# A change to a kernel

A Trainium2 kernel in Tile. Each change is traced through the code before it is run; then its result is given, and at the end why.

## The inputs

From the reference program:

~~~python
D_MODEL = 1024
BATCH = 1
SEQ = 256
DEPTH = 2
N_META = 16
NORM_EPS = 1e-6
ATTN_HEAD_DIM = 64
ATTN_HEADS = D_MODEL // ATTN_HEAD_DIM
ATTN_KV_HEADS = ATTN_HEADS // 8
ATTN_GROUPS = ATTN_HEADS // ATTN_KV_HEADS
ATTN_WIDTH = ATTN_HEADS * ATTN_HEAD_DIM
ATTN_KV_WIDTH = ATTN_KV_HEADS * ATTN_HEAD_DIM
ATTN_IN = 2 * ATTN_WIDTH + 2 * ATTN_KV_WIDTH
WINDOW = 128
ATTN_BLOCK = 128
DN_HEAD_DIM_K = 128
DN_HEAD_DIM_V = 128
DN_K_HEADS = D_MODEL // DN_HEAD_DIM_K
DN_V_HEADS = 2 * DN_K_HEADS
DN_KEY_WIDTH = DN_K_HEADS * DN_HEAD_DIM_K
DN_VALUE_WIDTH = DN_V_HEADS * DN_HEAD_DIM_V
DN_CONV = 4
DN_CHUNK = 64
DN_CONV_WIDTH = 2 * DN_KEY_WIDTH + DN_VALUE_WIDTH
DN_IN = DN_CONV_WIDTH + DN_VALUE_WIDTH + 2 * DN_V_HEADS
N_ATTN_LAYERS = (DEPTH + 1) // 2
N_DN_LAYERS = DEPTH // 2
DEPTH_2 = 1
BLOCK = 128
HEAD_DIM = 64
A_HEADS = D_MODEL // 256
A_V_DIM = 2 * HEAD_DIM
A_WIDTH = A_HEADS * A_V_DIM
B_HEADS = D_MODEL // 128
B_KV_HEADS = max(1, B_HEADS // 4)
EPS = 1e-6
def setup_inputs(seed=0):
    out = dict(first_inputs(seed))
    for name, value in second_inputs(seed + 1).items():
        if name != "x":
            out[name + "_2"] = value
    return out
def setup_inputs(seed=0):
    import zlib
    import numpy as np
    out = dict(_drawn_inputs(seed))
    spreads = {}
    factors = {'attn_norm_w': 8.0,
     'attn_q_norm_w': 8.0,
     'attn_k_norm_w': 8.0,
     'attn_sinks': 55.12,
     'dn_norm_w': 5.325,
     'dn_o_norm_w': 32.525,
     'norm_mix_2': 11.847,
     'lambda_q1_2': 200.0,
     'lambda_k1_2': 3.212,
     'lambda_q2_2': 21.84,
     'subln_gain_2': 200.0,
     'sink_logits_2': 64.0,
     'norm_ffn_2': 19.686,
     'norm_final_2': 23.005,
     'lambda_k2_2': 8.0}
    for name, (base, spread) in spreads.items():
        noise = np.random.default_rng([zlib.crc32(name.encode()), seed]).standard_normal(out[name].shape)
        drawn = base * np.exp(spread * noise) if base else spread * noise
        out[name] = __import__('jax').numpy.asarray(drawn.astype(out[name].dtype))
    for name, factor in factors.items():
        out[name] = (out[name] * factor).astype(out[name].dtype)
    return out
~~~

## The kernel

This version passes the check below. Parts that the changes do not touch are left out, as marked.

~~~python
import contextlib
import numpy as np
import concourse.bacc as bacc
import concourse.bass as bass
import concourse.tile as tile
from concourse import mybir
from concourse.bass_utils import run_bass_kernel_spmd
F32 = mybir.dt.float32
F32R = mybir.dt.float32r
AF = mybir.ActivationFunctionType
ALU = mybir.AluOpType
AX = mybir.AxisListType
D = 1024
KT = D // 128
NM = 16
S = 256
T = NM + S
# ... lines 18 to 24 left out
BIG = 1e30
# ... lines 26 to 28 left out
C_ATTN, C_DN, C_MIX, C_FFN = 0, 8, 16, 24
# ... lines 30 to 35 left out
class View:
# ... lines 37 to 58 left out
    def rearrange(self, *a, **k):
        return self._more(lambda x: x.rearrange(*a, **k))
    def bitcast(self, d):
        return View(self.tile, self.box, self.dims, self.steps + ((lambda x: x.bitcast(d)),), self.plain)
    def unsqueeze(self, d):
        return self._more(lambda x: x.unsqueeze(d))
# ... lines 65 to 105 left out
class Plan:
    def __init__(self, tc, sbuf, psum, slots):
        self.tc, self.nc, self.sbuf, self.psum, self.slots = tc, tc.nc, sbuf, psum, slots
        self.ops = []
# ... lines 110 to 116 left out
    def tile(self, shape, dtype=F32, tag=None, space="sbuf"):
        t = VTile(shape, dtype, tag, space, None)
        return View(t, tuple((0, s) for s in shape), tuple(range(len(shape))))
    def bank(self, tag):
        return self.tile([128, 512], F32, tag, "psum")
# ... lines 122 to 171 left out
    def mm(self, out, w, x, start=True, stop=True, after=(), n=None, fast=False, loose=False):
        m, n = out.parts, n or out.free
        passes = 1 if fast else 4
        kw = dict(start=start, stop=stop)
        if loose:
            kw["skip_group_check"] = True
        return self._rec("pe", "tensor", "matmul", (out, w, x), kw,
                         passes * max(m, n) / 2.4 + 3, [w, x], [out], after=after,
                         cols=passes * n * w.parts / 128)
# ... lines 181 to 186 left out
    def tr(self, out, src, ident):
        return self._rec("pe", "tensor", "transpose", (out, src, ident), {},
                         2 * max(out.free, src.parts) / 2.4 + 3, [src, ident], [out],
                         cols=2 * out.free * src.parts / 128)
    def act(self, out, src, func, bias=None, scale=None, accum=None, n=None, after=()):
        kw = dict(func=func)
        reads, writes = [src], [out]
        dur = 51 if isinstance(src, View) and src.tile.space == "psum" else 93
        if bias is not None:
            kw["bias"] = bias
            reads.append(bias)
            dur += 93 * isinstance(bias, View)
        if scale is not None:
            kw["scale"] = scale
            reads.append(scale)
            dur += 93 * isinstance(scale, View)
        if accum is not None:
            kw["accum_out"] = accum
            writes.append(accum)
            dur += 93
        return self._rec("act", "scalar", "activation", (out, src), kw,
                         dur + (n or out.free) / 1.2, reads, writes, table=TABLES.get(func), after=after)
# ... lines 209 to 214 left out
    def tt(self, out, a, b, op, n=None, eng="dve"):
        return self._dve("tensor_tensor", (out, a, b), dict(op=op), n or out.free, [a, b], [out], eng=eng)
# ... lines 217 to 233 left out
    def copy(self, out, a, n=None):
        return self._dve("tensor_copy", (out, a), {}, n or out.free, [a], [out], 2.0)
    def memset(self, out, v, eng="pool"):
        if eng == "pool":
            return self._rec("pool", "gpsimd", "memset", (out, v), {}, 100 + out.free / 0.96, [], [out])
        return self._rec("dve", "vector", "memset", (out, v), {}, 69 + out.free / 1.92, [], [out])
    def dma(self, out, src, nbytes, q="sync", slow=1.0, after=()):
        eng = {"sync": "sp", "scalar": "act", "gpsimd": "pool"}[q]
        dur = {"sp": 450.0, "act": 457.0, "pool": 1040.0}[eng]
        return self._rec(eng, q, "dma_start", (out, src), {}, dur, [src], [out],
                         xfer=slow * nbytes / 360.0, after=after)
# ... lines 245 to 381 left out
                            t.mem = pool.tile(list(t.shape), t.dtype, tag=t.tag, name=t.tag,
                                              bufs=self.slots[t.tag])
                r = o.emit()
                if TRACE is not None:
                    TRACE[getattr(getattr(r, "ins", r), "name", "?")] = (o, _)
# ... lines 387 to 393 stand in the diff
LAST = 4
TILED = {"b": 0, "d": 0}
RUSH = {}
WARM = 1
FIRST = 2
LEAD = 15
SHIFT = {"P": -10, "R": 10, "b": -20, "d": 60, "m": 60, "r": -20, "s": 40, "w": 20, "y": -40, "z": -30}
DVE_A = (0, 2, 4, 6)
# ... lines 402 to 404 left out
class Net:
# ... lines 406 to 413 left out
    def constants(self):
        p, a = self.p, self.a
        self.vec = self.const("vec", [128, N_VEC])
        p.dma(self.vec[:, 0:C_CONV], a["vec"][:, 0:C_CONV], 512 * C_CONV, "scalar")
        self.ident = self.const("ident", [128, 128])
        p.dma(self.ident, a["ident"], 65536, "gpsimd")
        p.dma(self.vec[:, C_CONV:], a["vec"][:, C_CONV:], 512 * (N_VEC - C_CONV), "gpsimd")
        self.pad = [self.const(f"pad{i}", [128, 256]) for i in range(4)]
        self.ones_d = self.const("ones_d", [128, 128])
        p.memset(self.ones_d, -0.5 / D)
        self.ones_h = self.const("ones_h", [128, 128])
        p.memset(self.ones_h, -0.5 / 128)
        self.eps = self.const("eps", [128, 4])
        p.memset(self.eps[:, 0:1], EPS)
# ... lines 428 to 434 stand in the diff
        p.memset(self.bd[64:128, 64:128], -0.5)
        for t in self.pad:
            p.memset(t, 0.0)
    def col(self, c):
        return self.vec[:, c:c + 1]
    def unit(self, src, n=1024):
# ... lines 441 to 444 left out
        for c in range(0, n, step):
            p.dma(raw[:, c:c + step], src[:, c:c + step], 512 * step)
# ... lines 447 to 468 left out
    def mm3(self, ps, wh, wl, xh, xl, first, last, after=(), loose=False):
        p = self.p
        f = p.mm(ps, wh, xh, first, False, fast=True, after=after, loose=loose)
        p.mm(ps, wh, xl, False, False, fast=True, loose=loose)
        p.mm(ps, wl, xh, False, last, fast=True, loose=loose)
        return f
    def project(self, src, x, t0=0, m=128, tag="mm", kt=KT):
        xh, xl = x
        cut = self.unit(src, kt * m)
        n = xh.box[2][1] - t0
        ps = self.p.bank(tag)[0:m, 0:n]
        for k in range(kt):
            self.mm3(ps, *cut(k * m, m), xh[:, k, t0:t0 + n], xl[:, k, t0:t0 + n],
# ... lines 482 to 515 left out
    def warm(self, func, after=()):
        self.p.act(self.p.tile([128, 4], F32, "sm")[:, 0:1], self.eps[:, 2:3], func, after=after)
    def rms(self, h, n, late=0, dve=(), tiled=False, bank="aux"):
        p = self.p
        ps = p.bank(bank)[:, 0:n]
# ... lines 521 to 537 left out
        if tiled:
            part = p.tile([128, T], F32, "sq")[:, 0:n]
            p.act(part, ps, AF.Copy, scale=-1.0)
# ... lines 541 to 543 left out
        rstd = p.tile([128, T], F32, "rstd")[:, 0:n]
        p.act(rstd, ps, AF.Abs_reciprocal_sqrt, scale=-2.0, bias=self.eps[:, 0:1])
        self.newton(rstd, ps, -0.5 * EPS, rstd)
        return rstd
    def rms_in(self, h, wcol, n=T, rush=0, **how):
# ... lines 549 to 552 left out
        for k in range(KT):
            p.act(xh[:, k, :], h[:, k, :], AF.Identity, scale=self.col(wcol + k))
            p.stt(xl[:, k, :], h[:, k, :], self.col(wcol + k), xh[:, k, :].bitcast(F32),
                  ALU.mult, ALU.subtract)
        rstd = self.rms(h, n, **how)
        p.late += rush
        return (xh, xl), rstd
# ... lines 560 to 574 left out
    def attention(self, h):
# ... lines 576 to 578 left out
        x, rstd = self.rms_in(h, C_ATTN, dve=DVE_A)
        def head_norm(ps, raw, ss):
            p.tt(raw, ps, rstd, ALU.mult)
# ... lines 582 to 585 left out
            p.act(ss, s, AF.Copy)
        kT = p.tile([128, T], F32, "c")
        kss = p.tile([128, T], F32, "c")
        kr = p.tile([128, T], F32, "c")
        head_norm(self.project(a["w_a"][:, 0], x), kT, kss)
# ... lines 591 to 612 stand in the diff
        qr = p.tile([128, 8, T], F32, "U")
        for g in range(2):
            gs = slice(4 * g, 4 * g + 4)
            for j in range(4 * g, 4 * g + 4):
                head_norm(self.project(a["w_a"][:, 2 + j], x), qT[:, j, :], qss[:, j, :])
            if g == 0:
                p.act(kr, kss, AF.Abs_reciprocal_sqrt, scale=-2.0 / 64, bias=self.eps[:, 0:1])
                p.ts(kss, kss, 1.0 / 64, ALU.mult)
                self.newton(kr, kss, -0.5 * EPS, kr)
                keys = p.stt(kT, kT, self.col(C_KN), kr, ALU.mult, ALU.mult)
                for e in range(2):
                    es, os_ = slice(64 * e, 64 * e + 64), slice(64 - 64 * e, 128 - 64 * e)
                    p.act(kh[es, e, :], kT[es], AF.Copy)
                    p.tt(kl[es, e, :], kT[es], kh[es, e, :].bitcast(F32), ALU.subtract)
                    for t in (kh, kl):
                        p.dma(t[os_, e, :], t[es, e, :], 64 * 4 * T, "gpsimd")
            p.act(qr[:, gs, :], qss[:, gs, :], AF.Abs_reciprocal_sqrt, scale=-2.0, bias=self.eps[:, 1:2])
            for j in range(4 * g, 4 * g + 4):
                self.newton(qr[:, j, :], qss[:, j, :], -32 * EPS, qr[:, j, :])
                p.stt(qT[:, j, :], qT[:, j, :], self.col(C_QN), qr[:, j, :], ALU.mult, ALU.mult)
# ... lines 633 to 637 left out
        def gate(j):
            half = p.tile([128, T], F32, "c")
            p.stt(half, self.project(a["w_a"][:, 10 + j], x), 0.5, rstd, ALU.mult, ALU.mult)
            p.act(sg[:, j, :], half, AF.Tanh)
            p.stt(sg[:, j, :], sg[:, j, :], 1.0, half, ALU.add, ALU.mult)
# ... lines 643 to 655 stand in the diff
            sm = p.tile([128, 4], F32, "sm")[:, 0:2]
            sink = self.vec[:, C_SINKM:C_SINKM + 2]
            wide = [128, 2, NM]
            p.red(m, t, ALU.max)
            p.tt(m, m, sink, ALU.max)
            p.tt(t, t, m.unsqueeze(2).to_broadcast(wide), ALU.subtract)
            p.tt(e0, sink, m, ALU.subtract)
            p.act(t, t, AF.Exp)
            p.act(e0, e0, AF.Exp)
            p.red(sm, t, ALU.add)
            p.tt(sm, sm, e0, ALU.add)
            p.recip(sm, sm)
            p.tt(t, t, sm.unsqueeze(2).to_broadcast(wide), ALU.mult)
# ... lines 669 to 680 stand in the diff
            p.dma(bias, a["bias_a"][:, j], 128 * 832 * 4, after=(keys,))
            m = p.tile([128, 4], F32, "sm")
            PP = p.tile([128, 2, 2, T], F32, "sys")
            wide = (144, T)
            for e in range(2):
                es = slice(64 * e, 64 * e + 64)
                os_ = slice(64 - 64 * e, 128 - 64 * e)
                q2 = p.tile([128, 256], F32R, "oh")
                p.act(q2[es], qT[es, j, NM:T], AF.Copy)
                p.tt(q2[os_], qT[es, j, NM:T], q2[es].bitcast(F32), ALU.subtract)
                sps, after = p.bank("aux"), ()
                for c0, w in ((0, 144), (144, T)):
                    q = q2[:, 0:128] if w == 144 else q2[:, 128:256]
                    p.mm(sps[:, c0:c0 + w], q, kh[:, e, 0:w], True, False, fast=True, after=after)
                    after = (p.mm(sps[:, c0:c0 + w], q, kl[:, e, 0:w], False, True, fast=True),)
                for b, c in enumerate((slice(0, 144), slice(144, 416))):
                    q = 2 * e + b
                    p.ttr(PP[:, e, b, 0:wide[b]], sps[:, c], bias[:, e, c], ALU.add, ALU.max,
# ... lines 699 to 701 left out
            pT = p.tile([128, 2, 384], F32, "M")
            pm = p.tile([128, 2, 2, NM], F32, "bv0")
            p.tt(pm, PP[:, :, :, 0:NM].rearrange("p e b k -> p b e k"),
                 sm.rearrange("p (e b) -> p b e", e=2).unsqueeze(3).to_broadcast([128, 2, 2, NM]),
                 ALU.mult, n=64)
            for e in range(2):
# ... lines 708 to 711 left out
                for i, (b, c0) in enumerate(((0, 16), (1, 16), (1, 144))):
                    p.tr(tps[:, i * 128:i * 128 + 128], PP[:, e, b, c0:c0 + 128], self.ident)
                p.act(pT[:, e, :], tps[:, 0:384], AF.Copy)
            tps = p.bank("aux")
            p.tr(tps[0:64, 0:128], pm.rearrange("p b e k -> p (b e k)"), self.ident)
            pM = self.pad[j % 2][:, 0:128]
            p.act(pM[0:64], tps[0:64, 0:128], AF.Copy)
            ops = p.bank("aux")
            first = p.mm(ops[:, 0:128], VM[:, 0, :], pM, True, False, loose=True)
            p.mm(ops[:, 128:256], VM[:, 1, :], pM, False, False, after=(first,), loose=True)
            with p.together():
                for i in range(2):
                    for e in range(2):
                        ec = slice(64 * e, 64 * e + 64)
                        p.mm(ops[ec, 128 * i:256], V[:, i, ec], pT[:, e, 256 * i:256 + 128 * i], False, i == 1, loose=True)
            p.act(osb[:, j, :], ops[:, 0:256], AF.Copy)
# ... lines 728 to 748 left out
    def deltanet(self, h):
        p, a = self.p, self.a
        keep = self.spill(h, T)
        mask = p.tile([128, 128], F32, "mask")
        p.dma(mask, a["mask"], 65536, "gpsimd")
        triu = p.tile([128, 128], F32, "mask")
        p.dma(triu, a["triu"], 65536, "gpsimd")
        x, rstd = self.rms_in(h, C_DN, tiled=TILED.get('b', True), rush=RUSH.get('b', 0))
        def conv(ps, ch, out, t0):
            n, t1 = T - t0, T - ps.box[1][1]
            cb = p.tile([128, T + 4], F32, "c")
            if t0 < 3:
                p.memset(cb[:, 0:3], 0.0)
            p.tt(cb[:, 3 + t1:3 + T], ps, rstd[:, t1:T], ALU.mult)
            acc = p.tile([128, T], F32, "c")[:, 0:n]
            tap = lambda i: self.col(C_CONV + 32 * i + ch)
            p.act(acc, cb[:, 3 + t0:3 + T], AF.Identity, scale=tap(3))
            for i in (2, 1, 0):
                p.stt(acc, cb[:, i + t0:i + T], tap(i), acc, ALU.mult, ALU.add)
            p.act(out, acc, AF.Silu)
        one = self.eps[:, 3:4]
        tok = lambda: p.tile([128, 2, 16], F32, "tok")
        tok0 = lambda: p.tile([16, 16], F32, "tok")
        def square_sums(src, group, t0):
            ps = p.bank("aux")
            for i, j in enumerate(group):
                sq = p.tile([128, T], F32, "sq")
                p.act(sq[:, t0:T], src[:, j, :], AF.Square)
                for n in range(2):
                    p.mm(ps[:, 4 * n + i:4 * n + i + 1], sq[:, NM + 128 * n:NM + 128 * n + 128], one)
                if t0 == 0:
                    p.mm(ps[0:NM, 8 + i:9 + i], sq[:, 0:NM], one)
            return ps
        def rsqrt_small(ss, c, shape, scale):
            r = p.tile(shape, F32, "tok")
            r2 = p.tile(shape, F32, "tok")
            p.act(r, ss, AF.Abs_reciprocal_sqrt, scale=-2.0, bias=c)
            p.tt(r2, r, r, ALU.mult)
            p.stt(r2, ss, scale, r2, ALU.add, ALU.mult)
            p.stt(r, r2, 1.5, r, ALU.add, ALU.mult)
            return r
        def by_head(r, n=None):
            if n is None:
                return r.unsqueeze(2).to_broadcast([16, 8, 2])
            return r[:, n, :].unsqueeze(2).to_broadcast([128, 8, 2])
        def heads2(t, n=None):
# ... lines 795 to 803 stand in the diff
        nbt, nbg = tok(), tok()
        gb = [p.tile([128, 8, T], F32, "U") for _ in range(2)]
        dec = [p.tile([128, 16, 128], F32, "U") for _ in range(2)]
        dec0 = p.tile([16, 16, NM], F32, "m0")
        kT = p.tile([128, 8, T], F32, "U")
        qT = p.tile([128, 8, S], F32, "U")
        ssk = p.tile([128, 2, 8], F32, "tok")
        ssk0 = p.tile([16, 8], F32, "tok")
        ssq = p.tile([128, 2, 8], F32, "tok")
        bsys = p.tile([128, 32], F32, "bsys")
        AT = [p.tile([128, 16, 128], F32, "U") for _ in range(2)]
        U = AT
        U0 = p.tile([128, 4, 128], F32, "u0")
        T64 = p.tile([128, 2, 16, 64], F32, "U")
        sz = [p.tile([128, 16, 128], F32, "U") for _ in range(2)]
        rt = p.tile([128, 2], F32, "tok")
# ... lines 820 to 827 stand in the diff
            return gb[h // 8][:, h % 8, c]
        def gates():
            w = p.tile([128, 1024], F32, "raw")[:, 0:256]
            p.dma(w, a["w_ba"], 131072)
            ps = p.bank("mm")[:, 0:T]
# ... lines 833 to 840 left out
            p.tt(rows, ps, rstd, ALU.mult)
            fold = p.tile([128, 32], F32, "fold")
            for q in range(4):
                rs = slice(32 * q, 32 * q + 32)
                p.copy(fold[rs], self.ident[rs, rs])
            ps = p.bank("aux")
# ... lines 847 to 857 stand in the diff
            y, u, ln, d = t3(), t3(), t3(), t3()
            bc = lambda c: self.vec[:, c:c + 16].unsqueeze(1).to_broadcast([128, 3, 16])
            p.tt(g, ba[:, :, 16:32], bc(C_DT), ALU.add, n=48)
            p.act(y, g, AF.Abs)
            p.act(y, y, AF.Exp, scale=-1.0)
# ... lines 863 to 869 left out
            p.ts(g, g, 0.0, ALU.max)
            p.tt(g, g, ln, ALU.add)
            ea = p.tile([128, 16], F32, "tok")
            p.act(ea, self.vec[:, C_ALOG:C_ALOG + 16], AF.Exp)
            p.stt(g, g, -1.0, ea.unsqueeze(1).to_broadcast([128, 3, 16]), ALU.mult, ALU.mult, n=48)
# ... lines 875 to 887 stand in the diff
            for i in range(2):
                src = scr_g[8 * i:8 * i + 8, :]
                p.dma(gb[i], View(src.tile, src.box, src.dims, src.steps + (
                    lambda x: x.unsqueeze(0).to_broadcast([128, 8, T]),), False), 128 * 8 * T * 4, "sync")
            p.act(eg, gc, AF.Exp)
            for i in range(2):
                hs = slice(8 * i, 8 * i + 8)
                p.tt(elg[:, hs], gb[i][:, :, 143], gc[:, 0, hs], ALU.subtract)
                p.tt(elg0[:, hs], gb[i][0:16, :, 15], gc0[:, hs], ALU.subtract)
                p.act(egl[:, hs], gb[i][:, :, 143], AF.Exp, n=8)
            p.act(elg, elg, AF.Exp)
            p.act(elg0, elg0, AF.Exp)
        def decays(i):
            n, hs = i // 4, range(4 * (i % 4), 4 * (i % 4) + 4)
            for h_ in hs:
                p.stt(dec[n][:, h_, :], gbh(h_, slice(NM + 128 * n, NM + 128 * n + 128)),
                      gc[:, n, h_:h_ + 1], mask, ALU.subtract, ALU.min)
            v = dec[n][:, hs[0]:hs[0] + 4, :]
            p.act(v, v, AF.Exp)
        def meta_decays():
            for i in range(2):
                hs = slice(8 * i, 8 * i + 8)
                p.tt(dec0[:, hs, :], gb[i][0:16, :, 0:NM],
                     gc0[:, hs].unsqueeze(2).to_broadcast([16, 8, NM]), ALU.subtract)
            p.tt(dec0, dec0, mask[0:16, 0:16].unsqueeze(1).to_broadcast([16, 16, NM]), ALU.min)
            p.act(dec0, dec0, AF.Exp)
        def key(j):
            conv(self.project(a["w_b"][:, j], x), 8 + j, kT[:, j, :], 0)
            if j % 4 == 3:
                gs = slice(j - 3, j + 1)
                ps = square_sums(kT, range(j - 3, j + 1), 0)
                p.act(ssk[:, :, gs], ps[:, 0:8].rearrange("p (n j) -> p n j", n=2), AF.Copy, n=8)
                p.act(ssk0[:, gs], ps[0:NM, 8:12], AF.Copy)
        def query(j):
            conv(self.project(a["w_b"][:, 8 + j], x, NM - 4), j, qT[:, j, :], NM)
            if j % 4 == 3:
                gs = slice(j - 3, j + 1)
                ps = square_sums(qT, range(j - 3, j + 1), NM)
                p.act(ssq[:, :, gs], ps[:, 0:8].rearrange("p (n j) -> p n j", n=2), AF.Copy, n=8)
            if j == 7:
                p.ts(ssq, ssq, 128 * EPS, ALU.mult, -64 * EPS * EPS, ALU.add)
# ... lines 929 to 943 stand in the diff
            for n in range(2):
                p.dma(bsys[64 * n:64 * n + 64], scr_b[n].rearrange("h (b c) -> (h b) c", c=32), 8192, "sync")
            p.ts(nbt, br, -1.0, ALU.mult)
            p.tt(nbg, eg, nbt, ALU.mult)
            p.tt(heads2(elg), heads2(elg), by_head(rk, 0), ALU.mult, n=16)
            p.tt(heads2(elg0), heads2(elg0), by_head(rk0), ALU.mult, n=16)
        def solve(sys, be, u, n, m):
            p.stt(sys, sys, -1.0, be.unsqueeze(1).to_broadcast([m, n, n]), ALU.mult, ALU.mult)
# ... lines 952 to 954 left out
            for s in range(n - 1):
                w = n - 1 - s
                tmp = p.tile([128, 256], F32, "tmp")[0:m, 0:(s + 1) * w].rearrange("p (i c) -> p i c", c=w)
                p.tt(tmp, u[:, 0:s + 1, s].unsqueeze(2).to_broadcast([m, s + 1, w]),
                     sys[:, s, s + 1:n].unsqueeze(1).to_broadcast([m, s + 1, w]), ALU.mult, n=(s + 1) * w)
                p.tt(u[:, 0:s + 1, s + 1:n], u[:, 0:s + 1, s + 1:n], tmp, ALU.add)
        def meta_system():
            rk, rk0 = done["rk"], done["rk0"]
            at0 = p.tile([16, 16, NM], F32, "m0")
            ps0 = p.bank("aux")
            for j in range(8):
                p.mm(ps0[0:16, 16 * j:16 * j + 16], kT[:, j, 0:NM], kT[:, j, 0:NM])
            p.tt(at0.rearrange("s (j e) c -> s j e c", e=2),
                 ps0[0:16, 0:128].rearrange("s (j c) -> s j c", c=16).unsqueeze(2).to_broadcast([16, 8, 2, 16]),
                 dec0.rearrange("s (j e) c -> s j e c", e=2), ALU.mult, n=256)
            p.tt(at0.rearrange("s (j e) c -> s j e c", e=2), at0.rearrange("s (j e) c -> s j e c", e=2),
                 rk0.unsqueeze(2).unsqueeze(3).to_broadcast([16, 8, 2, 16]), ALU.mult, n=256)
            scr_m = p.tile([16, 16, 16], F32, None, "dram")
            p.dma(scr_m.rearrange("h s c -> s h c"), at0, 16384, "sync", 8.0)
            sys0 = p.tile([16, 16, 16], F32, "m0")
            u0s = p.tile([16, 16, 16], F32, "m0")
            p.dma(sys0, scr_m, 16384, "sync")
            solve(sys0, brow[:, 0:NM], u0s, 16, 16)
            scr_n = p.tile([16, 16, 16], F32, None, "dram")
            p.copy(sys0, u0s.rearrange("p i c -> p c i"), n=256)
            p.dma(scr_n, sys0, 16384, "sync")
            for q in range(4):
                v = scr_n.rearrange("(g q) c i -> q c g i", q=4)[q]
                p.dma(U0[32 * q:32 * q + 16, :, 32 * q:32 * q + 16], v, 4096, "sync", 8.0)
        scr_a = p.tile([2, 16, 4, 32, 32], F32, None, "dram")
        def system(i):
            rk = done["rk"]
            n, j = i // 8, i % 8
            c = slice(NM + 128 * n, NM + 128 * n + 128)
            ps = p.bank("aux")[:, 0:128]
            p.mm(ps, kT[:, j, c], kT[:, j, c])
            p.stt(AT[n][:, 2 * j:2 * j + 2, :], ps.unsqueeze(1).to_broadcast([128, 2, 128]),
                  rk[:, n, j:j + 1], dec[n][:, 2 * j:2 * j + 2, :], ALU.mult, ALU.mult)
            if j == 7:
                for b in range(4):
                    q = slice(32 * b, 32 * b + 32)
                    p.dma(scr_a[n, :, b].rearrange("h s c -> s h c"), AT[n][q, :, q], 65536, "sync", 2.0)
        def inverses():
            sysb = p.tile([128, 32, 32], F32, "sys")
            us = p.tile([128, 32, 32], F32, "sys")
            p.dma(sysb, scr_a.rearrange("n h b s c -> (n h b) s c"), 524288, "sync")
            solve(sysb, bsys, us, 32, 128)
            scr_u = p.tile([2, 16, 4, 32, 32], F32, None, "dram")
            p.dma(scr_u.rearrange("n h b s c -> (n h b) s c"), us, 524288, "sync")
            ts_ = sysb
            p.copy(ts_, us.rearrange("p i c -> p c i"))
            scr_t = p.tile([2, 16, 4, 32, 32], F32, None, "dram")
            p.dma(scr_t.rearrange("n h b s c -> (n h b) s c"), ts_, 524288, "sync")
            p.memset(T64, 0.0)
            for n in range(2):
                for b in range(4):
                    q = slice(32 * b, 32 * b + 32)
                    p.dma(U[n][q, :, q], scr_u[n, :, b].rearrange("h s c -> s h c"), 65536, "sync", 2.0)
                    if b < 3:
                        o = slice(32, 64) if b == 1 else slice(0, 32)
                        p.dma(T64[q, n, :, o], scr_t[n, :, b].rearrange("h s c -> s h c"), 65536, "sync", 2.0)
        def weights(j):
            rk = done["rk"]
            for n in range(2):
                ps = p.bank("aux")[:, 0:128]
                p.mm(ps, kT[:, j, NM + 128 * n:NM + 128 * n + 128], qT[:, j, 128 * n:128 * n + 128])
                v = dec[n][:, 2 * j:2 * j + 2, :]
                p.stt(v, ps.unsqueeze(1).to_broadcast([128, 2, 128]), rk[:, n, j:j + 1], v,
                      ALU.mult, ALU.mult)
# ... lines 1024 to 1037 stand in the diff
        def values(j):
            bv = p.tile([128, 2, 2, 128], F32, "bv")
            bv0 = self.pad[2 + j % 2]
            for e in range(2):
                h_ = 2 * j + e
                vT = p.tile([128, T], F32, "c")
                conv(self.project(a["w_b"][:, 16 + h_], x), 16 + h_, vT, 0)
                ps = p.bank("aux")
                for n in range(2):
                    p.tr(ps[:, 128 * n:128 * n + 128], vT[:, NM + 128 * n:NM + 128 * n + 128], self.ident)
                p.tr(ps[0:NM, 256:384], vT[:, 0:NM], self.ident)
                for n in range(2):
                    p.act(bv[:, n, e, :], ps[:, 128 * n:128 * n + 128], AF.Copy, scale=bt[:, n, h_:h_ + 1])
                q = 32 * (h_ % 4)
                p.act(bv0[q:q + NM, 128 * e:128 * e + 128], ps[0:NM, 256:384], AF.Copy, scale=bt0[:, h_:h_ + 1])
            return bv, bv0
        def gate(g_):
            acc = [p.bank("mm") for _ in range(2)]
            for kk in range(0, KT, 2):
                cut = self.unit(a["w_bz"][:, g_, kk // 2])
                for k in (kk, kk + 1):
                    hi, lo = cut(512 * (k - kk), 512)
                    for n in range(2):
                        c = slice(NM + 128 * n, NM + 128 * n + 128)
# ... lines 1062 to 1064 left out
            for n in range(2):
                p.act(sz[n][:, 4 * g_:4 * g_ + 4, :].rearrange("p h d -> p (h d)"), acc[n], AF.Silu,
                      scale=rt[:, n:n + 1], n=512)
        def merge(n):
            X = p.tile([128, 16, 32], F32, "x1")
            for b in (0, 2):
                lo_, hi_ = slice(32 * b, 32 * b + 32), slice(32 * b + 32, 32 * b + 64)
                bk = p.bank("aux")
                with p.together():
                    for h_ in range(16):
                        p.mm(bk[hi_, 32 * h_:32 * h_ + 32], AT[n][lo_, h_, hi_], T64[lo_, n, h_, 0:32])
                p.tt(X[hi_], bk[hi_, :].rearrange("p (h i) -> p h i", i=32),
                     nbt[hi_, n, :].unsqueeze(2).to_broadcast([32, 16, 32]), ALU.mult, n=512)
                bk = p.bank("aux")
                with p.together():
                    for h_ in range(16):
                        p.mm(bk[lo_, 32 * h_:32 * h_ + 32], X[hi_, h_, :], U[n][hi_, h_, hi_])
                p.act(U[n][lo_, :, hi_], bk[lo_, :].rearrange("p (h i) -> p h i", i=32), AF.Copy, n=512)
                if b == 0:
                    bk = p.bank("aux")
                    with p.together():
                        for h_ in range(16):
                            p.mm(bk[hi_, 32 * h_:32 * h_ + 32], U[n][hi_, h_, hi_], X[hi_, h_, :])
                    p.act(T64[hi_, n, :, 0:32], bk[hi_, :].rearrange("p (h i) -> p h i", i=32), AF.Copy, n=512)
            lo_, hi_ = slice(0, 64), slice(64, 128)
            for g_ in range(2):
                hs = slice(8 * g_, 8 * g_ + 8)
                X2 = p.tile([128, 8, 64], F32, "M")
                bk = p.bank("aux")
                with p.together():
                    for i in range(8):
                        h_ = 8 * g_ + i
                        p.mm(bk[hi_, 64 * i:64 * i + 64], AT[n][lo_, h_, hi_], T64[lo_, n, h_, :])
# ... lines 1098 to 1100 left out
                with p.together():
                    for i in range(8):
                        h_ = 8 * g_ + i
                        p.mm(bk[lo_, 64 * i:64 * i + 64], X2[hi_, i, :], U[n][hi_, h_, hi_])
                p.act(U[n][lo_, hs, hi_], bk[lo_, :].rearrange("p (h i) -> p h i", i=64), AF.Copy, n=512)
        def heads(j, bv, bv0, ot, ss):
# ... lines 1107 to 1110 left out
            for n in range(2):
# ... lines 1112 to 1115 left out
                for e in range(2):
                    h_ = 2 * j + e
# ... lines 1118 to 1121 left out
                o1 = p.tile([128, 2, 128], F32, "o1")
                for e in range(2):
                    h_ = 2 * j + e
# ... lines 1125 to 1141 left out
                if n == 0:
# ... lines 1143 to 1145 left out
                    for e in range(2):
                        ec = slice(128 * e, 128 * e + 128)
                        h_ = 2 * j + e
# ... lines 1149 to 1151 left out
        def output(j):
# ... lines 1153 to 1159 left out
            g_ = j // 2
# ... lines 1161 to 1165 left out
            for i in range(4):
                for n in range(2):
                    v = sz[n][:, 4 * g_ + i, :]
# ... lines 1169 to 1171 left out
        steps = {"b": (1, gates), "d": (8, decays), "e": (1, meta_decays), "k": (8, key), "r": (1, key_norms), "x": (1, meta_system), "a": (16, system), "y": (1, inverses),
                 "q": (8, query), "w": (8, weights), "t": (8, tokens), "z": (4, gate), "m": (2, merge),
                 "s": (1, first_states), "v": (8, value), "h": (8, output)}
# ... lines 1175 to 1181 left out
        def lhs(k):
            ps = p.bank("aux")[:, 0:S]
            for n in range(2):
                p.tr(ps[:, 128 * n:128 * n + 128], sz[n][:, k, :], self.ident)
            xh = p.tile([128, S], F32R, "oh")
            xl = p.tile([128, S], F32R, "oh")
            p.act(xh, ps, AF.Identity, scale=self.col(C_ON))
# ... lines 1189 to 1192 left out
        for m, ps in enumerate(self.project_k(a["w_bo"], 16, lhs)):
            p.tt(hout[:, m, NM:T], ps, res[:, m, :], ALU.add)
        return hout
    def second_mixer(self, h):
        p, a = self.p, self.a
        keep = self.spill(h[:, :, NM:T], S)
        x, rstd = self.rms_in(h, C_MIX, tiled=TILED.get('c', True), rush=RUSH.get('c', 0))
        rq = rstd[:, NM:T]
        kh, kl = [[p.tile([128, w, 2, T], F32R, "U") for w in (4, 1)] for _ in range(2)]
        qs = [p.tile([128, 8, S], F32R, "U") for _ in range(2)]
        def key(i, t):
            k = p.tile([128, T], F32, "c")
            p.tt(k, self.project(a["w_c"][:, t], x), rstd, ALU.mult)
            g = i // 4
            for e in range(2):
                es = slice(64 * e, 64 * e + 64)
                hi, lo = kh[g][es, i % 4, e, :], kl[g][es, i % 4, e, :]
                p.act(hi, k[es], AF.Copy)
                p.tt(lo, k[es], hi.bitcast(F32), ALU.subtract)
            if i >= 3:
                for e in range(2):
                    es, os_ = slice(64 * e, 64 * e + 64), slice(64 - 64 * e, 128 - 64 * e)
                    for t_ in (kh[g], kl[g]):
                        p.dma(t_[os_, :, e, :], t_[es, :, e, :], 64 * 4 * T * t_.box[1][1], "gpsimd")
        for i in range(4):
            key(i, i)
        V = p.tile([128, 2, 5, 128], F32, "U")
        V0 = p.tile([128, 5, 128], F32, "ktok")
        p.memset(V0, 0.0)
        key(4, 8)
        for i, t in enumerate((4, 5, 6, 7, 9)):
            vT = p.tile([128, T], F32, "c")
            p.tt(vT, self.project(a["w_c"][:, t], x), rstd, ALU.mult)
            ps = p.bank("aux")
            for n, (t0, w) in enumerate(KEY_TILES):
# ... lines 1228 to 1242 stand in the diff
            for e in range(2):
                es, os_ = slice(64 * e, 64 * e + 64), slice(64 - 64 * e, 128 - 64 * e)
                p.act(qs[e][es, i, :], q[es], AF.Copy)
                p.tt(qs[e][os_, i, :], q[es], qs[e][es, i, :].bitcast(F32), ALU.subtract)
        lam = p.tile([128, 2, 64], F32, "c")
        es = p.tile([128, 4], F32, "sm")[:, 0:2]
# ... lines 1249 to 1251 left out
        p.red(es, lam, ALU.add)
        p.act(es, es, AF.Exp)
        p.stt(nl, es[:, 0:1], -1.0, es[:, 1:2], ALU.mult, ALU.add)
# ... lines 1255 to 1275 left out
        def turn(src, n, pT):
            ps = p.bank("aux")
            for i, (t0, w) in enumerate(KEY_TILES[:2]):
                p.tr(ps[:, 128 * i:128 * i + 128], src[:, t0:t0 + w], self.ident)
# ... lines 1280 to 1282 left out
        ss = p.tile([128, 4, S], F32, "M")
        r = p.tile([128, 4, S], F32, "M")
        for hd in range(HD):
            bias = p.tile([128, 2, T], F32, "M")
            p.dma(bias, a["bias_d"][:, :, hd], 128 * 2 * T * 4)
            pT = p.tile([128, 2, 2, 128], F32, "x1")
            ps0 = p.bank("aux")
            for n in range(2):
# ... lines 1291 to 1297 left out
                p.tr(ps0[0:NM, 128 * n:128 * n + 128], w[:, 0:NM], self.ident)
# ... lines 1299 to 1312 left out
        for j in range(4):
            bias = p.tile([128, 2, 2, T], F32, "M")
            p.dma(bias, a["bias_w"][:, j], 128 * 4 * T * 4)
            pT = [p.tile([128, 2, 2, 128], F32, "x1") for _ in range(2)]
            ps0 = p.bank("aux")
            for n in range(2):
# ... lines 1319 to 1321 left out
                pm = p.tile([128, 2, 2, NM], F32, "bv0")[:, 0]
# ... lines 1323 to 1332 left out
            with p.together():
                for i in range(2):
                    for e in range(2):
                        ec = slice(64 * e, 64 * e + 64)
# ... lines 1337 to 1346 left out
        p.act(r, ss, AF.Abs_reciprocal_sqrt, scale=-2.0)
# ... lines 1348 to 1367 left out
        for m, ps in enumerate(self.project_k(a["w_co"], 8, lambda k: (gh[:, k, :], gl[:, k, :]))):
            p.tt(hout[:, m, :], ps, res[:, m, :], ALU.add)
        return hout
    def ffn(self, h, out):
        p, a = self.p, self.a
        x, rstd = self.rms_in(h, C_FFN, S, tiled=TILED.get('d', True), bank=TILED.get('db','aux'), rush=RUSH.get('d', 0))
        self.roomy = ROOMY
        res = [[p.tile([128, 512], F32, t) for _ in range(2)] for t in ("bv", "sys")]
# ... lines 1376 to 1424 left out
            self.fin = p.tile([128, 8, 128], F32, "ktok").rearrange("p a b -> p (a b)")
# ... lines 1426 to 1436 left out
        p.act(r, v, AF.Abs_reciprocal_sqrt, scale=-2.0, bias=self.eps[:, 0:1])
# ... lines 1438 to 1456 left out
def shape_tables():
# ... lines 1458 to 1481 left out
    return dict(
        ident=np.eye(128, dtype=f), bias_a=np.ascontiguousarray(bias_a.astype(f).reshape(128, 2, 8, 416).transpose(0, 2, 1, 3)), bias_m=bias_m.astype(f),
        bias_d=np.ascontiguousarray(bias_d.astype(f)),
        bias_w=np.ascontiguousarray(bias_w.astype(f).reshape(128, 2, 2, 4, T).transpose(0, 3, 1, 2, 4)),
        mask=np.where(upper, f(BIG), f(-BIG)).astype(f), triu=upper.astype(f))
def layout(i):
# ... lines 1488 to 1529 left out
    ba, bb = i["w_branch_a_2"][0], pairs(i["w_branch_b_2"][0], 0, 8, 64)
# ... lines 1531 to 1562 left out
        with tc.tile_pool(name="sbuf", bufs=1) as sbuf, \
# ... lines 1564 to 1572 left out
~~~

## The check

Each version is built for the chip and then run in the instruction-level simulator with its race detector on. The run must end, and the outputs must be finite and agree with the reference within bounds. A version can fail by a data race, a semaphore race, a deadlock, NaN or inf, wrong values, a read of memory that it has not written, or a refusal by the build. The simulator fills memory that was never written with NaN and refuses most reads of bytes that still belong to an earlier tile. Tile gives a tile its slot at its first write; tiles of one tag take their slots in the order in which the code first writes them, while other ready work may be reordered; a deadlock over slots is found when the kernel is built.

## Change 1, to the kernel above

~~~diff
--- before.py
+++ after.py
@@ -387,7 +387,7 @@
 SLOTS = {
     "mm": 4, "aux": 4,
     "U": 11, "M": 3, "sys": 2, "raw": 3, "hi": 5, "lo": 5, "c": 8, "sq": 4, "rstd": 1, "sm": 8, "x1": 2,
-    "mask": 2, "tok": 26, "o1": 2, "row": 2, "t3": 6, "ba": 1, "m0": 3, "bsys": 1, "fold": 1,  "u0": 1, "tmp": 2, "bv": 2, "bv0": 2, "kt0": 1, "vm": 1, "w0": 1, "ktok": 1,
+    "mask": 2, "tok": 26, "o1": 2, "row": 2, "t3": 6, "ba": 1, "m0": 3, "bsys": 1, "fold": 1,  "u0": 1, "tmp": 2, "bv": 2, "bv0": 2, "kt0": 1, "vm": 1, "w0": 1, "elgq": 1, "ktok": 1,
     "S": 2, "vn": 2, "vs": 2, "r": 2, "oh": 4, "V0": 1, "lam": 4,
 }
 WEIGHTS = [0.69, 0.7, 0.7, 0.61]
@@ -428,7 +428,6 @@
         p.memset(self.eps[:, 1:2], 64 * EPS)
         p.memset(self.eps[:, 2:3], 1.0)
         p.memset(self.eps[:, 3:4], -0.5)
-        self.unity = self.eps[0:1, 2:3]
         self.bd = self.const("bd", [128, 128])
         p.memset(self.bd, 0.0)
         p.memset(self.bd[0:64, 0:64], -0.5)
@@ -591,22 +590,18 @@
         vT = p.tile([128, T], F32, "c")
         p.tt(vT, self.project(a["w_a"][:, 1], x), rstd, ALU.mult)
         V = p.tile([128, 3, 128], F32, "x1")
+        p.memset(V[:, 2, :], 0.0)
         vps = p.bank("aux")
         for i, (t0, n) in enumerate(KEY_TILES):
             p.tr(vps[0:n, i * 128:(i + 1) * 128], vT[:, t0:t0 + n], self.ident)
         p.act(V[:, 0:2, :], vps[:, 0:256], AF.Copy)
         p.act(V[0:NM, 2, :], vps[0:NM, 256:384], AF.Copy)
-        sel = p.tile([16, 4, 64], F32, "c")
-        p.memset(sel, 0.0)
         VM = p.tile([128, 2, 128], F32, "vm")
         p.memset(VM, 0.0)
         for b in range(2):
-            mps = p.bank("aux")
             for e in range(2):
-                q = 2 * b + e
-                p.copy(sel[:, q, 32 * b + 16 * e:32 * b + 16 * e + 16], self.ident[0:16, 0:16])
-                p.mm(mps[0:64, 64 * e:64 * e + 64], sel[:, q, :], V[0:NM, 2, 64 * e:64 * e + 64])
-            p.act(VM[0:64, b, :], mps[0:64, 0:128], AF.Copy)
+                q, ec = 32 * b + 16 * e, slice(64 * e, 64 * e + 64)
+                p.dma(VM[q:q + NM, b, ec], V[0:NM, 2, ec], 4096, "gpsimd")
         qT = p.tile([128, 8, T], F32, "U")
         qss = p.tile([128, 8, T], F32, "U")
         kh, kl = [p.tile([128, 2, T], F32R, "bv") for _ in range(2)]
@@ -643,13 +638,14 @@
         def meta():
             biasm = p.tile([128, 2, NM], F32, "c")
             p.dma(biasm, a["bias_m"], 16384, "gpsimd", after=(keys,))
-            qm = p.tile([128, 8, NM], F32, "c")
-            p.copy(qm, qT[:, :, 0:NM])
             t = p.tile([128, 2, NM], F32, "c")
             for e in range(2):
                 es = slice(64 * e, 64 * e + 64)
+                qm = p.tile([128, 8, NM], F32, "c")
+                p.memset(qm, 0.0)
+                p.copy(qm[es], qT[es, :, 0:NM])
                 sps = p.bank("aux")[:, 0:NM]
-                p.mm(sps, qm[es].rearrange("p j t -> p (j t)"), kT[es, 0:NM])
+                p.mm(sps, qm.rearrange("p j t -> p (j t)"), kT[:, 0:NM])
                 p.tt(t[:, e, :], sps, biasm[:, e, :], ALU.add)
             m = p.tile([128, 4], F32, "sm")[:, 0:2]
             e0 = p.tile([128, 4], F32, "sm")[:, 0:2]
@@ -669,12 +665,13 @@
             pps = p.bank("aux")
             for e in range(2):
                 p.tr(pps[0:NM, 128 * e:128 * e + 128], t[:, e, :], self.ident)
-            pm = p.tile([NM, 256], F32, "x1")
-            p.act(pm, pps[0:NM, 0:256], AF.Copy)
+            pm = p.tile([128, 256], F32, "x1")
+            p.memset(pm, 0.0)
+            p.act(pm[0:NM], pps[0:NM, 0:256], AF.Copy)
             ops = p.bank("aux")
             for e in range(2):
                 ec = slice(64 * e, 64 * e + 64)
-                p.mm(ops[ec, 0:128], V[0:NM, 2, ec], pm[:, 128 * e:128 * e + 128])
+                p.mm(ops[ec, 0:128], V[:, 2, ec], pm[:, 128 * e:128 * e + 128])
             p.act(om, ops[:, 0:128], AF.Copy)
         def pair(j):
             bias = p.tile([128, 2, 416], F32, "M")
@@ -795,9 +792,8 @@
             v = t if n is None else t[:, n, :]
             return v.rearrange("p (j e) -> p j e", e=2)
         row = lambda: p.tile([16, T], F32, "row")
-        id16 = self.ident[0:16, 0:16]
         beta, g = [p.tile([128, 3, 16], F32, "t3") for _ in range(2)]
-        bt, bt0, gt, gt0 = beta[:, 0:2, :], beta[0:NM, 2, :], g[:, 0:2, :], g[0:NM, 2, :]
+        bt, bt0, gt = beta[:, 0:2, :], beta[0:NM, 2, :], g[:, 0:2, :]
         gc, gc0, gr, brow = tok(), tok0(), row(), row()
         eg, elg, elg0 = tok(), p.tile([128, 16], F32, "tok"), tok0()
         egl = p.tile([128, 16], F32, "tok")
@@ -820,8 +816,7 @@
         ktok = p.tile([128, 8, 128], F32, "ktok")
         kt0 = p.tile([128, 4, 128], F32, "kt0")
         W0 = p.tile([128, 4, 128], F32, "w0")
-        for t in (U0, kt0):
-            p.memset(t, 0.0)
+        p.memset(U0, 0.0)
         xh, xl = x
         done = {}
         def gbh(h, c):
@@ -847,11 +842,11 @@
             for t, (t0, w) in enumerate(KEY_TILES):
                 p.mm(ps[0:w, 32 * t:32 * t + 32], rows[:, t0:t0 + w], fold)
                 if t < 2:
-                    p.mm(ps[:, 96 + t:97 + t], rstd[0:1, t0:t0 + w], self.unity)
+                    p.tr(ps[:, 128 + 128 * t:256 + 128 * t], rstd[:, t0:t0 + w], self.ident)
             t3 = lambda: p.tile([128, 3, 16], F32, "t3")
             ba = p.tile([128, 3, 32], F32, "ba")
             p.memset(ba, 0.0)
-            p.act(rt, ps[:, 96:98], AF.Copy)
+            p.act(rt.unsqueeze(2), ps[:, 128:384].rearrange("p (t c) -> p t c", t=2)[:, :, 0:1], AF.Copy, n=2)
             p.act(ba[:, 0:2, :].rearrange("p n h -> p (n h)"), ps[:, 0:64], AF.Copy, n=64)
             p.act(ba[0:NM, 2, :], ps[0:NM, 64:96], AF.Copy)
             p.act(beta, ba[:, :, 0:16], AF.Sigmoid, n=48)
@@ -875,13 +870,13 @@
             ps = p.bank("aux")
             for n in range(2):
                 p.mm(ps[:, 16 * n:16 * n + 16], triu, gt[:, n, :])
-            p.mm(ps[0:16, 32:48], triu[0:16, 0:16], gt0)
+            p.mm(ps[0:16, 32:48], triu[:, 0:16], g[:, 2, :])
             p.act(gc.rearrange("p n h -> p (n h)"), ps[:, 0:32], AF.Copy, n=32)
             p.act(gc0, ps[0:16, 32:48], AF.Copy)
             ps = p.bank("aux")
             for n in range(2):
                 p.mm(ps[0:16, NM + 128 * n:NM + 128 * n + 128], gt[:, n, :], triu)
-            p.mm(ps[0:16, 0:NM], gt0, triu[0:16, 0:16])
+            p.mm(ps[0:16, 0:NM], g[:, 2, :], triu[:, 0:16])
             p.act(gr, ps[0:16, 0:T], AF.Copy)
             scr_g = p.tile([16, T], F32, None, "dram")
             p.dma(scr_g, gr, 17408, "sync")
@@ -929,15 +924,17 @@
         def key_norms():
             done["rk"] = rk = rsqrt_small(ssk, self.eps[:, 0:1], [128, 2, 8], -0.5 * EPS)
             done["rk0"] = rk0 = rsqrt_small(ssk0, self.eps[0:NM, 0:1], [16, 8], -0.5 * EPS)
-            br, br0 = tok(), tok0()
+            br, br0 = tok(), p.tile([128, 16], F32, "tok")
+            p.memset(br0, 0.0)
             for n in range(2):
                 p.tt(heads2(br, n), heads2(bt, n), by_head(rk, n), ALU.mult, n=16)
-            p.tt(heads2(br0), heads2(bt0), by_head(rk0), ALU.mult, n=16)
+            p.tt(heads2(br0[0:NM]), heads2(bt0), by_head(rk0), ALU.mult, n=16)
             ps = p.bank("aux")
             for n in range(2):
                 p.tr(ps[0:16, NM + 128 * n:NM + 128 * n + 128], br[:, n, :], self.ident)
-            p.tr(ps[0:16, 0:NM], br0, id16)
-            p.act(brow, ps[0:16, 0:T], AF.Copy)
+            p.tr(ps[0:16, T:T + 128], br0, self.ident)
+            p.act(brow[:, NM:T], ps[0:16, NM:T], AF.Copy)
+            p.act(brow[:, 0:NM], ps[0:16, T:T + NM], AF.Copy)
             scr_b = p.tile([2, 16, 128], F32, None, "dram")
             for n in range(2):
                 p.dma(scr_b[n], brow[:, NM + 128 * n:NM + 128 * n + 128], 8192, "sync")
@@ -1024,14 +1021,20 @@
         def tokens(j):
             ps = p.bank("aux")
             p.tr(ps[:, 0:128], kT[:, j, NM:NM + 128], self.ident)
-            p.tr(ps[0:NM, 128:256], kT[:, j, 0:NM], self.ident)
             p.act(ktok[:, j, :], ps[:, 0:128], AF.Copy)
+        def first_states():
+            kx = p.tile([128, 4, 4, 32], F32, "M")
+            p.memset(kx, 0.0)
             for e in range(2):
-                h_ = 2 * j + e
-                q = 32 * (h_ % 4)
-                p.act(kt0[q:q + NM, j // 2, :], ps[0:NM, 128:256], AF.Copy, scale=elg0[:, h_:h_ + 1])
-        def first_states():
+                p.copy(kx.rearrange("p g (i e) c -> p g i e c", e=2)[:, :, :, e, 0:NM],
+                       kT[:, :, 0:NM].rearrange("p (g i) c -> p g i c", i=2), n=128)
+            elgq = p.tile([128, 4], F32, "elgq")
+            for q in range(4):
+                p.copy(elgq[32 * q:32 * q + NM], elg0.rearrange("p (g q) -> p q g", q=4)[:, q, :], n=4)
             for g_ in range(4):
+                ps = p.bank("aux")[:, 0:128]
+                p.tr(ps, kx[:, g_].rearrange("p q c -> p (q c)"), self.ident)
+                p.act(kt0[:, g_, :], ps, AF.Copy, scale=elgq[:, g_:g_ + 1])
                 ps = p.bank("aux")[:, 0:128]
                 p.mm(ps, U0[:, g_, :], kt0[:, g_, :])
                 p.act(W0[:, g_, :], ps, AF.Copy)
@@ -1228,15 +1231,11 @@
                 p.tr(ps[0:w, 128 * n:128 * n + 128], vT[:, t0:t0 + w], self.ident)
             p.act(V[:, :, i, :], ps[:, 0:256].rearrange("p (n d) -> p n d", n=2), AF.Copy)
             p.act(V0[0:NM, i, :], ps[0:NM, 256:384], AF.Copy)
-        sel = p.tile([16, 2, 32], F32, "c")
-        p.memset(sel, 0.0)
         VM = p.tile([128, 2, 128], F32, "vm")[:, 0]
         p.memset(VM, 0.0)
-        mps = p.bank("aux")
         for e in range(2):
-            p.copy(sel[:, e, 16 * e:16 * e + 16], self.ident[0:16, 0:16])
-            p.mm(mps[0:32, 64 * e:64 * e + 64], sel[:, e, :], V0[0:NM, 4, 64 * e:64 * e + 64])
-        p.act(VM[0:32], mps[0:32, 0:128], AF.Copy)
+            ec = slice(64 * e, 64 * e + 64)
+            p.dma(VM[16 * e:16 * e + NM, ec], V0[0:NM, 4, ec], 4096, "gpsimd")
         for i in range(8):
             q = p.tile([128, T], F32, "c")[:, 0:S]
             p.stt(q, self.project(a["w_c"][:, 10 + i], x, NM), 0.125, rq, ALU.mult, ALU.mult)
~~~

### Trace

1. Hunks in the diff's order.
- `SLOTS` gains `"elgq": 1`.
- `self.unity` goes.
- Attention: `V[:, 2, :]` (tag "x1") is zeroed. The `sel` tile and two "aux" banks give way to four gpsimd DMAs from `V` into `VM`.
- `meta()`: `qm` is one zeroed full-height "c" tile per `e`, and the product runs over 128 partitions. `pm` becomes a zeroed [128, 256] tile, tag "x1".
- `id16`, `gt0` and the memset of `kt0` go; `U0` keeps its memset.
- `gates()`: `rt` comes from transposes of `rstd` into columns 128:384. The meta sums of `g` use `triu[:, 0:16]` and `g[:, 2, :]` over 128 rows.
- `key_norms()`: `br0` becomes a zeroed [128, 16] "tok" tile, its transpose goes to columns T:T+128, and `brow` is written in two parts.
- `tokens` no longer writes `kt0`. `first_states` builds `kx` (tag "M") and `elgq` (tag "elgq"), and writes `kt0` from a transpose scaled by `elgq`.
- Second mixer: the `sel` product gives way to two DMAs into `VM`.

2. Attention's `V` and `VM`. Does the new read of `V[:, 2, ec]` over 128 rows meet unwritten bytes? `p.memset(V[:, 2, :], 0.0)` covers all partitions, and `p.act(V[0:NM, 2, :], ...)` then fills 0..15. The memset closes it. For the DMAs, b=0,e=0 writes rows 0..15 columns 0..63; b=0,e=1 writes rows 16..31 columns 64..127; b=1 writes rows 32..47 and 48..63. The old selector `sel[:, q, 32*b+16*e : ...]` put the same rows in the same places. `p.memset(VM, 0.0)` supplies the rest, and both ends are SBUF, which a DMA may reach. The writes are ordered through the tile dependencies.

3. `meta()`. At e=0, `qm[0:64]` holds the queries and `qm[64:128]` is zero, so the contraction with `kT[:, 0:NM]` adds zero times finite keys; `kT` is fully written by `head_norm` and scaled by `keys`. At e=1 the halves swap. The free size is 8*16=128, so the output is [128, 16] as before. Tag "c" gains one tile here and loses `sel` earlier. With 8 slots, the printed lines show `kss`, `kr` and `vT` already finished, so no circular hold is visible. `pm` is [128, 256], 1024 bytes, inside an "x1" slot that already holds `V`'s 1536 bytes. It is zeroed, then rows 0..15 are written; the rows of `V[:, 2, :]` from 16 on are zero too.

4. `gates()`, `rt`. Bank layout: the fold products use columns 0..95, and the transposes use 128..255 and 256..383, inside 512. `rstd` has 128 partitions, and `rms` yields it from an all-ones style product, so column 0 of each transpose is rstd of partition 0 along tokens, the value the old `unity` product carried. The read `[:, :, 0:1]` is [128, 2, 1], matching `rt.unsqueeze(2)`. Nothing in the bank accumulates, so the clearing of written-bits by each start does no harm.

5. `gates()`, `g[:, 2, :]`. Rows 16..127 of slice 2 are not zero: `ba` is zeroed there, but `g` then gets `C_DT` added and a softplus. Do these leak into the sums? Row s, column c of `triu` is nonzero only where the mask `upper` holds, and the old code used it as a causal prefix sum, so for c<16 the rows s>=16 hold zero. The values are finite because `p.memset(ba, 0.0)` precedes them and the ops cover all three slices. So both sums equal the old ones. The definition of `upper` is left out, but its name and use agree.

6. `key_norms()`. `br0` is zeroed over 128 rows, then `heads2(br0[0:NM])` fills 0..15. The transpose writes 16 rows by columns 272..399, inside the bank. `brow[:, NM:T]` reads columns 16..271, written by n=0 (16..143) and n=1 (144..271); `brow[:, 0:NM]` reads 272..287. All are written.

7. `first_states`, `kx`. The memset covers [128, 4, 4, 32], 2048 bytes, in "M", whose slot holds at least 2*2*272*4=4352. The copy at e=0 puts `kT[:, 2g+i, 0:16]` at q=2i, and e=1 at q=2i+1. With h=2j+e and j=2g+i, h%4=2i+e=q, so the head order holds. The transpose of `kx[:, g_]` puts key rows at partitions 32q..32q+15 and zeros at 32q+16..32q+31.

8. `first_states`, `elgq`. Who writes all 128 rows of `elgq = p.tile([128, 4], F32, "elgq")`? The loop writes `elgq[32 * q:32 * q + NM]`: q=0 rows 0..15, q=1 rows 32..47, q=2 rows 64..79, q=3 rows 96..111. Starts at 0, 32, 64, 96 match quadrants, and the source `elg0` is [16, 16] with column 4g+q, giving the right gain. Rows 16..31, 48..63, 80..95 and 112..127 have no writer. There is no memset of `elgq`, unlike `kx` above and `br0`.

9. Following the read: `p.act(kt0[:, g_, :], ps, AF.Copy, scale=elgq[:, g_:g_ + 1])` takes the scale for all 128 partitions, in the first trip g_=0. The Trainium skill on ScalarE states that scale may be a per-partition pointer operand, applied to each partition's elements. So 64 unwritten scale values are read. The tag "elgq" has one slot and one tile in the whole kernel, so no earlier tile left finite bytes under that tag, and the simulator's fill is NaN.

10. Could zero data save it? `ps` is zero in those rows, but 0 times NaN is NaN. So `kt0` rows 16..31 and so on become NaN. Next, `p.mm(ps, U0[:, g_, :], kt0[:, g_, :])` contracts over 128 rows; `U0` is zero there, yet 0*NaN spoils every sum, and `W0` with it. The old code avoided this with the memset of `kt0` plus writes of 16 rows; the new `kt0` write is full-height.

11. Second mixer. `V0` is zeroed then rows 0..15 written; DMAs put e=0 into `VM` rows 0..15 and e=1 into rows 16..31, after the memset, as the old selector did. Leftover uses of `id16`, `gt0` and `self.unity` in left-out lines cannot be judged.

12. Weighing: the other hunks hold on the printed lines. The one fault is certain on every schedule: `elgq` has half its partitions never written, and the scaled copy into `kt0` reads them. NaN downstream is its consequence; the read of unwritten memory comes first. The forecast is a failure by that read, with the NaN label as the nearest alternative.

Verdict before the run: it reads memory that it has not written, or goes out of bounds (chance of passing: 4 in 100).

### Result

The version read memory that it had not written, or went out of bounds.

~~~text
RuntimeError: Attempt to read data for sbuf tensor elgq_2948 (id: 508) accessed memory that's partially uninitialized
~~~

## Trying a fix

Steps 8 and 9 found this fault. The tensor `elgq_2948` in the message is the one tile of tag "elgq", whose four copies fill 64 of its 128 rows, and "partially uninitialized" fits the full-height scale read in `first_states`. A repair must give the other rows a finite value before the copies.

~~~diff
--- before.py
+++ after.py
@@ -1030,4 +1030,5 @@
                        kT[:, :, 0:NM].rearrange("p (g i) c -> p g i c", i=2), n=128)
             elgq = p.tile([128, 4], F32, "elgq")
+            p.memset(elgq, 0.0)
             for q in range(4):
                 p.copy(elgq[32 * q:32 * q + NM], elg0.rearrange("p (g q) -> p q g", q=4)[:, q, :], n=4)
~~~

The memset writes all 128 rows, and the four copies overlap it, so they are ordered after it. The gap rows of `kt0` then become zero times zero, as the old memset left them. No slot or byte is added. The remaining risk is a second fault behind the first one, such as a left-out use of `gt0`, a hold over the slots of "M" or "c", or wrong values; the build already got through, so this weighs little. Chance of passing: 88 in 100.

The patched version passed the check.

The run confirms that the missing rows of `elgq` were the fault and that nothing behind it fails the check; the patched version was not run on a chip. The patch is a cure: the gap rows get a defined scale. It gives up no part of the change and adds only one memset that the four copies wait for. The try's "must" is too strict, because a zeroed `kt0` written in 16-row pieces with the written rows of `elgq` would not read the gap rows either, but it would take back the full-height write. No run tested the other hunks alone.

## Why change 1 failed

The deciding rule comes from the check: a per-partition `scale` tile must be written before it is read, even where the data it scales is zero.

In the kernel before change 1, `kt0` was itself memset and written only in 16-row pieces with `elg0`, so no full-height scale was read.

A chip (not run) would be exposed too: the Trainium skill's ScalarE page has scale multiply each element, so leftover bytes that are NaN or infinite would turn zero rows into NaN and spoil `W0`. Finite leftovers would do no damage.

The trace in hindsight. The forecast was right, for the right cause. Steps 8 and 9 decided it, and both hold.

Step 5 rested on the left-out definition of `upper`, step 4 on the left-out body of `rms`, and step 11 left other uses of `id16`, `gt0` and `self.unity` open. The patched version, which adds only one memset, passed with all of them in place, so none of them fails the check. Step 10's NaN chain was not reached: the checker stopped at the read of `elgq`.

To carry over. When a change replaces 16-row pieces with one full-height instruction, check that every operand, including a per-partition `scale` tile, is written on all 128 partitions, even where the data it multiplies is zero.
